# A change to a kernel

A Trainium2 kernel in raw Bass. Each change is traced through the code before it is run; then its result is given, and at the end why.

## The inputs

From the reference program:

~~~python
D_MODEL = 1024
BATCH = 1
SEQ = 256
DEPTH = 2
GRID_W = 64
CTX_LEN = 256
N_MIXERS = 4
BLOCK = 128
WINDOW = 128
WIN_HEADS = 16
WIN_KV = 4
WIN_HD = 64
AX_HEADS = 8
AX_KV = 2
AX_HD = 128
ML_HEADS = 4
ML_DK = 128
ML_DV = 256
ML_CHUNK = 128
D_FF = 2816
ROPE_THETA = 10000.0
EPS = 1e-6
NEG = -1e30
DEPTH_2 = 1
HEAD_DIM = 64
N_NSA_HEADS = 8
N_NSA_KV = 2
NSA_GROUP = N_NSA_HEADS // N_NSA_KV
N_FOX_HEADS = 8
D_NSA = N_NSA_HEADS * HEAD_DIM
D_FOX = N_FOX_HEADS * HEAD_DIM
D_MIX = D_NSA + D_FOX
D_KV = N_NSA_KV * HEAD_DIM
D_PROJ = D_NSA + 6 * D_KV + 3 * N_NSA_HEADS + 3 * D_FOX + N_FOX_HEADS
CMP_BLOCK = 32
CMP_STRIDE = 16
CMP_HIDDEN = 128
SEL_BLOCK = 64
SEL_TOPK = 16
WINDOW_2 = 512
Q_BLOCK = 128
N_EXPERTS = 32
TOP_K = 4
D_FF_2 = D_MODEL
SWIGLU_LIMIT = 7.0
SWIGLU_ALPHA = 1.702
PLE_DIM = 256
NEG_2 = -1e30
FORCED_SCORE = 1e9
_drawn_inputs = setup_inputs
def setup_inputs(seed=0):
    out = dict(first_inputs(seed))
    for name, value in second_inputs(seed + 1).items():
        if name != "x":
            out[name + "_2"] = value
    return out
def setup_inputs(seed=0):
    import zlib
    import numpy as np
    out = dict(_drawn_inputs(seed))
    spreads = {}
    factors = {'win_q_norm': 4.206,
     'win_k_norm': 3.993,
     'win_sink': 8.0,
     'pe_cmp_k_2': 3.532,
     'b_router_2': 3.022,
     'b_up_2': 8.0,
     'b_down_2': 8.0,
     'ln_ple_2': 150.082,
     'ln_f_2': 22.85}
    for name, (base, spread) in spreads.items():
        noise = np.random.default_rng([zlib.crc32(name.encode()), seed]).standard_normal(out[name].shape)
        drawn = base * np.exp(spread * noise) if base else spread * noise
        out[name] = jnp.asarray(drawn.astype(out[name].dtype))
    for name, factor in factors.items():
        out[name] = (out[name] * factor).astype(out[name].dtype)
    return out
~~~

## The kernel

This version passes the check below. Parts that the changes do not touch are left out, as marked.

~~~python
from contextlib import ExitStack
import numpy as np
import concourse.bass as bass
from concourse import mybir
F32 = mybir.dt.float32
F32R = mybir.dt.float32r
I32 = mybir.dt.int32
ALU = mybir.AluOpType
ACT = mybir.ActivationFunctionType
AX_X = mybir.AxisListType.X
P = 128
D = 1024
KC = D // P
T = 256
TT = 2 * T
# ... lines 16 to 34 left out
CELL = 2048
CELLS = 6
HALVES = 12
MCELLS = HALVES
# ... lines 39 to 42 left out
for _name, _w in [("cond", 16), ("norm_mix", 16), ("norm_ffn", 16), ("ada_b", 96), ("conv", 264), ("sc_conv", 24),
# ... lines 44 to 51 left out
for _name, _w in [("ident", 128), ("mean", 128), ("head_mean", 128), ("rot", 128), ("before", 128), ("tri", 128),
                  ("ones", 128), ("slot", 128), ("pair", 32), ("band", 1024), ("cos", 256), ("sin", 256)]:
# ... lines 54 to 59 left out
    TAB2[_name] = (_n, _w)
    _n += _w
NTAB2 = _n
DENSE = dict(ada=(1, 48), qkv=(1, 6), win_out=(1, 4), up0=(2, 11), down0=(1, 11), sc_in=(1, 12), sc_out=(1, 4),
             up1=(2, 11), down1=(1, 11), w_in=(1, 11), cmp=(1, 2), w_out=(1, 4), w_ple=(1, 1), gate=(1, 4))
# ... lines 65 to 75 stand in the diff
    for name, (times, items) in DENSE.items():
        plan[name] = dict(times=times, items=items, first=[], source=source, split=split)
        source += times * items
        if name in SPLIT_STAGES:
            split += times * items
    plan["moe"] = dict(first=[])
    for name, base, items in RUNS:
        times = plan[name].get("times", 1)
        if name in ("moe", "w_ple"):
            at = 0
        where = [(at + k) % CELLS for k in range(items)]
        for k, c in enumerate(where):
            same = [x for x in range(items) if where[x] == c]
            n = same.index(k)
            plan[name]["first"].append(dict(cell=c, landed=16 * (loads[c] + n + 1), more=16 * len(same),
                                            before=(name, base + k - CELLS, 0) if n else last[c],
                                            again=(name, base + k - CELLS, 0) if n else (name, base + same[-1], -1)))
        for k, c in enumerate(where):
            loads[c] += times if name != "moe" else 0
            last[c] = (name, base + k, times - 1)
        at = (at + items) % CELLS
    return plan, source
SPLIT_STAGES = ("qkv", "up0", "sc_in", "up1", "w_in", "w_out", "gate")
PLAN, DENSE_ITEMS = plan_weights()
ROUTE_EXP = 5
ROUTE_CHOSEN = 9
H_UPDATES = dict(win_out=8, down0=16, sc_out=24, down1=32, w_out=40, moe=48, ple=56)
NORMS = [dict(T=TT, shift=True, ready=None), dict(T=T, shift=True, ready=H_UPDATES["win_out"]),
         dict(T=T, shift=True, ready=H_UPDATES["down0"]), dict(T=T, shift=True, ready=H_UPDATES["sc_out"]),
         dict(T=T, shift=False, ready=H_UPDATES["down1"], gain="ln1"),
         dict(T=T, shift=False, ready=None, gain="gn", groups=2),
         dict(T=T, shift=False, ready=H_UPDATES["w_out"], gain="ln2"),
# ... lines 108 to 119 left out
def build(nc, wdense, wmoe, small_d, tab_d, tab2_d, x_d, ctx_d, p_d, wg_d, wr_d, bup_d, bdown_d, out_d):
    with ExitStack() as stack:
# ... lines 122 to 125 left out
        ring = sb("ring", [P, MCELLS * CELL])
        ring_at = nc.sbuf_base - MCELLS * CELL * 4
        hT = sb("hT", [P, KC, TT])
        aT_ = sb("aT", [P, KC * TT])
        aT_at = nc.sbuf_base - KC * TT * 4
        A = sb("A", [P, 11264])
        A_at = nc.sbuf_base - 11264 * 4
        W = sb("W", [P, 3072])
        sq = sb("sq", [P, 2, TT])
        rstd = sb("rstd", [P, TT])
# ... lines 136 to 146 left out
        ps = stack.enter_context(nc.psum_tensor("ps", [P, 8, 512], F32))
        def vec(name, a=0, b=None):
            o, w = SMALL[name]
            return small[:, o + a:o + (w if b is None else b)]
# ... lines 151 to 153 left out
        ident = table("ident")
        aT = aT_[:].rearrange("p (c t) -> p c t", c=KC)
        aL = aT_[:, 0:KC * T].rearrange("p (c t) -> p c t", c=KC)
        landed = [sem(f"weights_landed{c}") for c in range(CELLS)]
        consts_in = sem("consts_in")
        h_in = sem("h_in")
        conds_ready = sem("conds_ready")
        ada_out, ada_copied, ada_turned = sem("ada_out"), sem("ada_copied"), sem("ada_turned")
        mod_ready = sem("mod_ready")
# ... lines 163 to 167 left out
        wd_hi = placed("wd_hi", ring_at + 4 * CELLS * CELL, 2 * CELL)[:].rearrange("p (b k n) -> p b k n", b=2, k=KC)
        wd_lo = placed("wd_lo", ring_at + 4 * (CELLS + 2) * CELL, 2 * CELL)[:].rearrange("p (b k n) -> p b k n", b=2, k=KC)
        aT_hi = placed("aT_hi", aT_at, KC * TT)[:].rearrange("p (c t) -> p c t", c=KC)
        aT_lo = placed("aT_lo", ring_at + 4 * (CELLS + 4) * CELL, KC * TT)[:].rearrange("p (c t) -> p c t", c=KC)
        aL_hi = placed("aL_hi", ring_at + 4 * (CELLS + 4) * CELL, KC * T)[:].rearrange("p (c t) -> p c t", c=KC)
        aL_lo = placed("aL_lo", ring_at + 4 * (CELLS + 5) * CELL, KC * T)[:].rearrange("p (c t) -> p c t", c=KC)
        split_hi, split_lo = sem("split_hi"), sem("split_lo")
        def cell(c):
            return ring[:, c * CELL:(c + 1) * CELL].rearrange("p (k n) -> p k n", k=KC)
        def has_landed(e, name, k, i=0):
            x = PLAN[name]["first"][k]
            e.wait_ge(landed[x["cell"]], i * x["more"] + x["landed"])
            return cell(x["cell"])
        def split_count(name, k, i=0):
            return PLAN[name]["split"] + i * PLAN[name]["items"] + k + 1
        def may_split(e, name, k, i=0):
            if k >= 2:
                e.wait_ge(*used(name, k - 2, i))
            elif not isinstance(i, int):
                e.wait_ge(*used(name, PLAN[name]["items"] - 1, i - 1))
            elif name != SPLIT_STAGES[0]:
                last = SPLIT_STAGES[SPLIT_STAGES.index(name) - 1]
                e.wait_ge(*used(last, PLAN[last]["items"] - 1, PLAN[last]["times"] - 1))
        def modulated(g):
            return 3 + 2 * (g + 1) + sum(v % 6 in (1, 4) for v in range(g + 1))
# ... lines 193 to 201 stand in the diff
        vall = A[:, 7168:8192].rearrange("p (t d) -> p t d", t=4)
        winPT = [A[:, 8192 + 1024 * b:9216 + 1024 * b].rearrange("p (k q) -> p k q", k=4) for b in range(2)]
        winL = [x.rearrange("p (h s k) -> p h s k", h=2, s=2) for x in (W[:, 0:2048], A[:, 2048:4096])]
        rope_tmp = A[:, 8192:8704].rearrange("p (b t) -> p b t", b=2)
        rt = A[:, 9216:10240].rearrange("p (b t) -> p b t", b=2)
        ff = A[:, 0:FC * TT]
        qk_proj, qk_sq, qk_ss, qk_root = sem("qk_proj"), sem("qk_sq"), sem("qk_ss"), sem("qk_root")
        qk_inv, qk_scaled, qk_rot, qk_rope = sem("qk_inv"), sem("qk_scaled"), sem("qk_rot"), sem("qk_rope")
        qk_width = lambda t: TT if t < 2 else T
        qk_bank = lambda t: ps[:, (0, 1, 5)[t % 3], 0:qk_width(t)]
        v_proj, v_ready, kd_ready = sem("v_proj"), sem("v_ready"), sem("kd_ready")
        att_s, att_l, att_nm = sem("att_s"), sem("att_l"), sem("att_nm")
        att_e, att_inv, att_p, att_t = sem("att_e"), sem("att_inv"), sem("att_p"), sem("att_t")
        att_pt, att_o, att_out = sem("att_pt"), sem("att_o"), sem("att_out")
        wo_out = sem("wo_out")
        ffs = [{k: sem(f"ffn{L}_{k}") for k in ("up", "center", "shift", "silu", "act", "fed", "down")} for L in range(2)]
# ... lines 218 to 224 stand in the diff
        def sc_buf(kind, b):
# ... lines 226 to 232 stand in the diff
                return dict(win_out=wo_out, sc_in=sc_proj, sc_out=sc_out)[name], 2 * k + 2
            if name in ("up0", "up1"):
                return ffs[int(name[-1])]["up"], i * 22 + 2 * k + 2
            if name in ("down0", "down1"):
                S = ffs[int(name[-1])]
                return (S["fed"], k + 1) if k < 10 else (S["down"], KC)
            if name == "w_in":
                return (tm_proj, {2: 1, 9: 2, 10: 3}[k]) if k in (2, 9, 10) else \
                    (in_proj, 2 * (k + 1) if k < 2 else 2 * k)
            if name == "cmp":
                return cmp_proj, k + 1
            if name == "w_out":
# ... lines 245 to 247 left out
            if name == "gate":
# ... lines 249 to 267 left out
        st_rows = [hT[:, :, T:TT], A[:, 8512:8512 + KC * T].rearrange("p (c t) -> p c t", c=KC)]
        L2 = W[:, 0:2048].rearrange("p (b s k) -> p b s k", b=4, s=2)
        PT2 = W[:, 2048:3072].rearrange("p (b k) -> p b k", b=2)
# ... lines 271 to 281 left out
        def up_cells(k):
            return ring[:, k * CELL:(k + 2) * CELL].rearrange("p (q k h n) -> p k h q n", q=2, k=4, h=2)
        def down_cells(k):
            return ring[:, k * CELL:(k + 2) * CELL].rearrange("p (h k n) -> p k h n", h=2, k=4)
# ... lines 286 to 311 left out
        b_up = W[:, 0:16 * PASSES]
        b_down = W[0:NE, 2048:3072]
        b_raw = W[0:2 * NE, 1024:2048]
# ... lines 315 to 331 left out
        moe = {k: sem("moe_" + k) for k in MOE_SEMS}
# ... lines 333 to 361 left out
        def _(sp):
            def load(name, k, i, replaced):
                p = PLAN[name]
                c = p["first"][k]["cell"]
                if replaced is not None:
                    sp.wait_ge(*free(*replaced))
                sp.dma_start(ring[:, c * CELL:(c + 1) * CELL], wdense[p["source"] + k + i * p["items"]]).then_inc(landed[c], 16)
            def stream(name):
                p = PLAN[name]
                for k in range(p["items"]):
                    load(name, k, 0, p["first"][k]["before"])
                if p["times"] > 1:
                    with sp.Fori(1, p["times"]) as i:
                        for k in range(p["items"]):
                            _, item, ago = p["first"][k]["again"]
# ... lines 377 to 387 stand in the diff
            sp.wait_ge(ffs[1]["down"], KC)
            sp.dma_start(tab2[:], tab2_d).then_inc(tab2_in, 16)
            stream("cmp")
            stream("w_out")
            sp.wait_ge(b_o, 32)
# ... lines 393 to 396 left out
            sp.dma_start(hT[:, 0:2, T:TT], p_d).then_inc(p_in, 16)
            def load_cell(k, e):
                sp.dma_start(ring[:, k * CELL:(k + 1) * CELL], wmoe[ORDER[k] + e * MCELLS]).then_inc(moe_landed[k], 16)
            def expert_weights():
                for k in range(MCELLS):
                    if k < CELLS:
                        sp.wait_ge(*free(*PLAN["moe"]["first"][k]["before"]))
                    elif k == CELLS:
# ... lines 405 to 426 left out
            stream("w_ple")
            stream("gate")
# ... lines 429 to 432 left out
        def _(pool):
            def dup_keys():
                for t in range(2):
                    pool.wait_ge(qk_rope, 3 * (t + 1))
                    for g in range(2 * t, 2 * t + 2):
                        for half in range(2):
                            pool.tensor_copy(kd[64 * half:64 * half + 64, g * TT:(g + 1) * TT],
# ... lines 440 to 473 left out
            stage2()
        @block.scalar
        def _(act):
            def consts():
                act.dma_start(small[:], small_d).then_inc(consts_in, 16)
# ... lines 479 to 487 stand in the diff
                act.activation(unread[:, column:column + 1], table("ones", 0, 1), function)
            def round_item(name, k, i=0):
                w = has_landed(act, name, k, i)
                may_split(act, name, k, i)
                act.activation(wd_hi[:, k % 2], w, ACT.Copy).then_inc(split_hi, 1)
            def first_items():
                for g in range(FIRST_GROUPS):
                    ada_copy(g)
                for k in range(2):
                    round_item("qkv", k)
            def norm(n, src=None, before=lambda: None):
# ... lines 499 to 501 left out
                for c in range(KC):
                    if x["ready"]:
                        act.wait_ge(h_updated, x["ready"] - (0 if n == 8 else (KC - 1 - c)))
                    if c >= 2:
                        act.wait_ge(norm_sum, 8 * n + c - 1)
# ... lines 507 to 512 stand in the diff
                    for c in range(KC):
                        for s in range(Tn // T):
                            act.wait_ge(norm_scaled, x["scaled0"] + c * (Tn // T) + s + 1)
                            cols = slice(s * T, (s + 1) * T)
                            shift = dict(bias=mod[:, 48 * layer + 24 * which + c, s:s + 1]) if x["shift"] else {}
                            act.activation((aT_hi if Tn == TT else aL_hi)[:, c, cols], sq[:, c % 2, cols] if Tn == TT else aL[:, c, :],
                                           ACT.Identity if x["shift"] else ACT.Copy, **shift).then_inc(norm_hi, 1)
            def window_qkv():
# ... lines 521 to 525 left out
                for t in range(10):
# ... lines 527 to 532 left out
                    if t in (1, 2, 3, 5):
                        round_item("qkv", {1: 2, 2: 3, 3: 4, 5: 5}[t])
# ... lines 535 to 538 left out
                    if t in QKV_GROUPS:
                        ada_copy(QKV_GROUPS[t])
                root(9)
            def win_attention():
                def exps(c):
                    for b in range(2):
# ... lines 545 to 550 left out
                        act.activation(st[:, 12 + 2 * b:14 + 2 * b], st[:, 4 + 2 * b:6 + 2 * b], ACT.Exp,
                                       bias=vec("sink", 2 * c + b, 2 * c + b + 1)).then_inc(att_e, 1)
# ... lines 553 to 563 left out
                for c in range(10):
# ... lines 565 to 570 left out
                    if c - 1 in ATT_GROUPS:
                        ada_copy(ATT_GROUPS[c - 1])
            def ffn(L, Tn):
                S = ffs[L]
                bring_in(ACT.Silu, L)
                with act.Fori(0, 2) as i:
                    for j in range(11):
# ... lines 578 to 584 left out
                        act.activation(ffn_buf(2, b, Tn), ffn_buf(0, b, Tn), ACT.Silu).then_inc(S["silu"], 1)
# ... lines 586 to 590 left out
            def short_conv():
                for n in range(KC):
                    b = n % 2
                    for k in sc_due(n):
                        round_item("sc_in", k)
# ... lines 596 to 600 left out
                    act.activation(sc_buf(2, b), sc_buf(1, b), ACT.Copy, scale=vec("sc_conv", 8 + n, 9 + n)).then_inc(sc_center, 1)
            def block2_in():
                for f in range(16):
                    for k in w_in_due(f):
                        round_item("w_in", k)
# ... lines 606 to 620 left out
                round_item("w_in", 10)
# ... lines 622 to 701 left out
            def ple():
                for n in range(KC):
                    if n in (2, 4):
                        round_item("gate", n // 2 + 1)
# ... lines 706 to 708 left out
                    act.activation(sq[:, n % 2, 0:T], ps[:, n % 4, T:TT], ACT.Sigmoid).then_inc(ple_sig, 1)
            consts()
            act.wait_ge(h_in, 32)
            act.wait_ge(mod_ready, 1)
# ... lines 713 to 715 left out
            for k in range(2):
                round_item("up0", k)
            norm(1)
            ffn(0, T)
            for k in range(2):
                round_item("sc_in", k)
            norm(2)
            short_conv()
            for k in range(2):
                round_item("up1", k)
            norm(3)
            ffn(1, T)
            for k in range(2):
                round_item("w_in", k)
# ... lines 730 to 734 left out
            for k in range(2):
                round_item("w_out", k)
            act.wait_ge(b_out, 8)
            norm(5, oT2)
            for k in range(2, 4):
                round_item("w_out", k)
# ... lines 741 to 745 left out
            for k in range(2):
                round_item("gate", k)
# ... lines 748 to 750 left out
        @block.vector
        def _(dve):
            def constants():
                dve.memset(conds, 0.0).then_inc(conds_ready, 1)
# ... lines 755 to 762 stand in the diff
                    n = 8 * g + 4 * a
                    dve.tensor_tensor(mod[:, n:n + 4, :], ps[:, 7, 0:16].rearrange("p (b a s) -> p a b s", b=4, a=2)[:, a],
                                      vec("ada_b", n, n + 4).unsqueeze(2).broadcast_to([P, 4, 2]), ALU.add).then_inc(mod_ready, 1)
                if g % 6 in (1, 4):
                    layer, which = g // 6, g % 6 // 4
                    gain = vec(("norm_mix", "norm_ffn")[which], 8 * layer, 8 * layer + 8)
                    dve.wait_ge(mod_ready, modulated(g) - 1)
                    dve.scalar_tensor_tensor(out=ag[:, 2 * layer + which], in0=mod[:, 8 * g:8 * g + 8, :], scalar=1.0,
                                             in1=gain.unsqueeze(2).broadcast_to([P, 8, 2]),
                                             op0=ALU.add, op1=ALU.mult).then_inc(mod_ready, 1)
            def split_item(name, k, i=0):
                dve.wait_ge(split_hi, split_count(name, k, i))
                dve.tensor_tensor(wd_lo[:, k % 2], cell(PLAN[name]["first"][k]["cell"]), wd_hi[:, k % 2].bitcast(F32),
                                  ALU.subtract).then_inc(split_lo, 1)
            def invert(n):
                cols = slice(0, NORMS[n]["T"] * NORMS[n]["groups"])
                dve.wait_ge(norm_root, n + 1)
                dve.reciprocal(rstd[:, cols], rstd[:, cols]).then_inc(norm_inv, 1)
            def norm(n, src=None):
# ... lines 782 to 784 left out
                def scaled(c, s):
                    return sq[:, c % 2, s * T:(s + 1) * T] if Tn == TT else aL[:, c, :]
                def scale(c, s):
                    gain = ag[:, n, c, s:s + 1] if n < 4 else vec(x["gain"], c, c + 1)
                    r = c * G // KC if G > 1 else s
                    if Tn == TT and c >= 2:
# ... lines 791 to 794 left out
                def split(c, s):
                    hi, lo = ((aT_hi, aT_lo) if Tn == TT else (aL_hi, aL_lo))
                    hi, lo = hi[:, c, s * T:(s + 1) * T].bitcast(F32), lo[:, c, s * T:(s + 1) * T]
                    dve.wait_ge(norm_hi, x["split0"] + c * S + s + 1)
                    if x["shift"]:
                        dve.scalar_tensor_tensor(out=lo, in0=scaled(c, s), scalar=mod[:, 48 * (n // 2) + 24 * (n % 2) + c, s:s + 1], in1=hi,
# ... lines 801 to 807 stand in the diff
                        if c < KC:
                            scale(c, s)
                    for s in range(S):
                        if c >= 1 and x["split"]:
                            split(c - 1, s)
            def window_qkv():
                def rope(t):
# ... lines 815 to 822 left out
                    dve.tensor_tensor(dst, dst, rope_tmp[:, b, :], ALU.add).then_inc(qk_rope, 1)
                for t in range(10):
                    b = t % 2
                    if t in (1, 2, 4, 6):
                        split_item("qkv", {1: 2, 2: 3, 4: 4, 6: 5}[t])
# ... lines 828 to 830 left out
                    dst, gain = (kn[:, t, :], vec("k_gain")) if t < 2 else (qall[:, t - 2, :], qg[:])
# ... lines 832 to 835 left out
                    if t - 1 in QKV_GROUPS:
                        modulation(QKV_GROUPS[t - 1])
                rope(9)
            def win_attention():
                def scores(c):
# ... lines 841 to 844 left out
                    for b in range(2):
                        dve.memset(st[:, 30:31], 0.0)
                        for s in range(2):
                            dve.tensor_tensor_reduce(winL[c % 2][:, b, s, :], ps[:, 2 * b + s, :], table("band", s * TT, (s + 1) * TT), 1.0, -3e38,
                                                     ALU.add, ALU.max, st[:, 2 * b + s:2 * b + s + 1]).then_inc(att_l, 1)
                        dve.wait_ge(att_l, 4 * c + 2 * b + 2)
                        dve.tensor_scalar(st[:, 4 + 2 * b:6 + 2 * b], st[:, 2 * b:2 * b + 2], vec("sink", 2 * c + b, 2 * c + b + 1), -1.0,
                                          ALU.max, ALU.mult).then_inc(att_nm, 1)
                def sums(c):
                    st = stats[:, 32 * (c % 2):32 * (c % 2) + 32]
                    dve.wait_ge(att_e, 6 * c + 6)
                    dve.tensor_tensor(st[:, 16:20], st[:, 8:12], st[:, 12:16], ALU.add).then_inc(att_inv, 1)
# ... lines 857 to 863 left out
                for c in range(9):
# ... lines 865 to 868 left out
                    if c - 2 in ATT_GROUPS:
                        modulation(ATT_GROUPS[c - 2])
            def residual(signal, Tn, gate):
                for n in range(KC):
                    dve.wait_ge(signal, n + 1)
                    for s in range(Tn // T):
                        dst = hT[:, n, s * T:(s + 1) * T]
                        y = ps[:, n, s * T:(s + 1) * T]
                        dve.scalar_tensor_tensor(out=dst, in0=y, scalar=mod[:, gate + n, s:s + 1], in1=dst,
                                                 op0=ALU.mult, op1=ALU.add).then_inc(h_updated, 1)
            def ffn(L, Tn, after):
                S = ffs[L]
                with dve.Fori(0, 2) as i:
                    for j in range(11):
                        jj, b = i * 11 + j, j % 2
                        for s in range(2):
# ... lines 885 to 887 left out
                            dve.scalar_tensor_tensor(out=c[:, :, 1:T], in0=y[:, :, 0:T - 1],
                                                     scalar=conv(L, 0, s)[:, bass.ds(jj, 1)], in1=c[:, :, 1:T],
                                                     op0=ALU.mult, op1=ALU.add).then_inc(S["shift"], 1)
                            dve.wait_ge(S["shift"], jj * 4 + 2 * s + 1)
                            dve.scalar_tensor_tensor(out=c[:, :, 0:T - 1], in0=y[:, :, 1:T],
                                                     scalar=conv(L, 2, s)[:, bass.ds(jj, 1)], in1=c[:, :, 0:T - 1],
                                                     op0=ALU.mult, op1=ALU.add).then_inc(S["shift"], 1)
                        if j + 2 < 11:
                            split_item(f"up{L}", j + 2, i)
                    with dve.If(i < 1):
                        for k in range(2):
                            split_item(f"up{L}", k, i + 1)
                for k in range(2):
                    split_item(after, k)
                residual(S["down"], Tn, 48 * L + 40)
            def short_conv():
                for n in range(KC):
                    b = n % 2
                    for k in sc_due(n):
                        split_item("sc_in", k)
                    w = lambda tap: vec("sc_conv", 8 * tap + n, 8 * tap + n + 1)
# ... lines 909 to 916 left out
                    dve.scalar_tensor_tensor(out=o[:, 1:T], in0=cu[:, 0:T - 1], scalar=w(0), in1=o[:, 1:T],
                                             op0=ALU.mult, op1=ALU.add).then_inc(sc_shift, 1)
                    dve.wait_ge(sc_shift, 2 * n + 1)
                    dve.scalar_tensor_tensor(out=o[:, 0:T - 1], in0=cu[:, 1:T], scalar=w(2), in1=o[:, 0:T - 1],
                                             op0=ALU.mult, op1=ALU.add).then_inc(sc_shift, 1)
# ... lines 922 to 927 left out
            def block2_in():
# ... lines 929 to 942 left out
                dve.tensor_tensor(as2(0), z, vec("b_fg").unsqueeze(1).broadcast_to([P, 2, 8]), ALU.add).then_inc(gate_x, 1)
# ... lines 944 to 952 left out
            def attention2():
                PER = 84
                with dve.Fori(0, 2) as i:
# ... lines 956 to 961 left out
                    def scores(u):
                        b, kind = u % 4, u % 4
# ... lines 964 to 985 left out
                    def sums(u):
                        b, kind = u % 4, u % 4
# ... lines 988 to 1001 left out
                        for s in range(2):
# ... lines 1003 to 1006 left out
                            else:
                                gate = gates[:, s, bass.ds(i * 12 + 3 * (u // 4) + kind, 1)]
                                dve.tensor_scalar(Lu, Lu, inv, gate, ALU.mult, ALU.mult).then_inc(b_p, 1)
# ... lines 1010 to 1015 left out
            def plain_residual(signal, src, value=lambda n: n + 1):
                for n in range(KC):
                    dve.wait_ge(signal, value(n))
                    dve.tensor_tensor(hT[:, n, 0:T], src(n), hT[:, n, 0:T], ALU.add).then_inc(h_updated, 1)
            def route():
# ... lines 1021 to 1046 left out
                for s in range(2):
                    step(dve.tensor_tensor_reduce(ew[:, s, :], ew[:, s, :], chosen[:, s, :], 1.0, 0.0, ALU.mult, ALU.add, rst[:, 2 + s:3 + s]))
# ... lines 1049 to 1056 left out
                step(dve.scalar_tensor_tensor(out=pos[:, :, 0:NE], in0=ps[:, 5, 0:2 * NE].rearrange("p (s n) -> p s n", s=2),
                                              scalar=1.0, in1=chosen, op0=ALU.add, op1=ALU.mult))
# ... lines 1059 to 1062 left out
                step(dve.tensor_scalar(pos[:, :, 0:NE], pos[:, :, 0:NE], -1.0, None, ALU.add))
                own()
            def spill():
# ... lines 1066 to 1072 left out
                step(dve.scalar_tensor_tensor(out=key, in0=key, scalar=-1.0, in1=table("slot", 0, groups), op0=ALU.add, op1=ALU.subtract))
                for r in range(LATER):
                    step(dve.tensor_scalar(later[:, :, r * NE:(r + 1) * NE], pos[:, :, 0:NE], float(-CAP * (r + 1)), None, ALU.add))
# ... lines 1076 to 1082 left out
                for s in range(2):
                    step(dve.tensor_tensor(left[:, s, 0:groups], later[:, s, 0:groups], done, ALU.add))
                for j in range(SPILL):
                    step(dve.tensor_scalar(mine, key, first8[:, j:j + 1], None, ALU.is_equal))
                    own()
                    step(dve.tensor_tensor(mine_e, mine[:, 0:NE], mine[:, NE:2 * NE], ALU.add))
                    own()
                    step(dve.tensor_tensor(mine_e, mine_e, mine[:, 2 * NE:3 * NE], ALU.add))
                    own()
                    step(dve.tensor_tensor_reduce(junk[:, 0:NE], mine_e, table("slot", 0, NE), 1.0, 0.0, ALU.mult, ALU.add, spill_f[:, j:j + 1]))
                    for s in range(2):
                        own()
                        step(dve.tensor_tensor_reduce(junk, mine, later[:, s, 0:groups], 1.0, 0.0, ALU.mult, ALU.add, pos[:, s, NE + j:NE + j + 1]))
                        own()
                        step(dve.tensor_tensor_reduce(junk[:, 0:NE], mine_e, wt[:, s, 0:NE], 1.0, 0.0, ALU.mult, ALU.add, wt[:, s, NE + j:NE + j + 1]))
# ... lines 1098 to 1101 left out
                    step(dve.tensor_reduce(b_up[:, 16 * (NE + j):16 * (NE + j + 1)], by_expert, AX_X, ALU.add))
                    own()
                dve.tensor_copy(spill_e[:], spill_f).then_inc(spill_ready, 1)
            def experts(M):
# ... lines 1106 to 1110 left out
                def one(p, e):
# ... lines 1112 to 1118 left out
                    for j in range(2):
# ... lines 1120 to 1122 left out
                        dve.tensor_tensor(m_gl[:, j].rearrange("p c h n -> p (c h) n"), ps[:, 6 + j, :].rearrange("p (c n) -> p c n", c=8),
                                          b_up[:, bass.ds(e * 16 + 8 * j, 8)].unsqueeze(2).broadcast_to([P, 8, CAP]),
                                          ALU.add).then_inc(moe["glu"], 1)
# ... lines 1126 to 1129 left out
                        dve.scalar_tensor_tensor(out=m_up[:, j], in0=l, scalar=1.0, in1=g, op0=ALU.add, op1=ALU.mult).then_inc(moe["glu"], 1)
# ... lines 1131 to 1143 left out
            def ple():
                for n in range(KC):
                    if n in (2, 4):
                        split_item("gate", n // 2 + 1)
                    dve.wait_ge(ple_sig, n + 1)
                    dve.tensor_tensor(W[:, (n % 2) * T:(n % 2 + 1) * T], ps[:, n % 4, 0:T], sq[:, n % 2, 0:T], ALU.mult).then_inc(ple_x, 1)
# ... lines 1150 to 1166 stand in the diff
            ffn(0, T, "sc_in")
            dve.wait_ge(h_updated, H_UPDATES["down0"])
            norm(2)
            short_conv()
            dve.wait_ge(h_updated, H_UPDATES["sc_out"])
            norm(3)
            ffn(1, T, "w_in")
            dve.wait_ge(h_updated, H_UPDATES["down1"])
# ... lines 1175 to 1179 left out
            for k in range(2):
                split_item("w_out", k)
            norm(5, oT2)
            for k in range(2, 4):
                split_item("w_out", k)
            plain_residual(w_out_done, lambda n: ps[:, n, 0:T])
            dve.wait_ge(h_updated, H_UPDATES["w_out"])
# ... lines 1187 to 1192 left out
            for k in range(2):
                split_item("gate", k)
# ... lines 1195 to 1200 left out
        def _(pe):
# ... lines 1202 to 1207 left out
            def split_tile(out, name, k, half, a_hi, a_lo, signal, i=0):
                x = NORMS[dict(qkv=0, up0=1, sc_in=2, up1=3, w_in=4, w_out=5, gate=7)[name]]
# ... lines 1210 to 1226 left out
                        tokens = slice(s * P, (s + 1) * P)
                        pe.matmul(out, a_hi[:, c, tokens], wd_hi[:, b, c, :], start=(c == 0), stop=False)
                        pe.matmul(out, a_hi[:, c, tokens], wd_lo[:, b, c, :], start=False, stop=False)
                        mm = pe.matmul(out, a_lo[:, c, tokens], wd_hi[:, b, c, :], start=False, stop=(c == KC - 1))
                mm.then_inc(signal, 1)
# ... lines 1232 to 1251 stand in the diff
                norm_sums(0)
                for g in range(FIRST_GROUPS):
                    ada(g)
                    ada_turn(g)
            def norm_sums(n):
                x = NORMS[n]
                Tn, G = x["T"], x["groups"]
                for c in range(KC):
                    pe.wait_ge(norm_sq, 8 * n + c + 1)
                    g = c * G // KC
                    pe.matmul(ps[:, x["bank"], g * T:g * T + Tn], table("mean"), sq[:, c % 2, 0:Tn],
# ... lines 1263 to 1268 stand in the diff
                def square_sum(t):
                    pe.wait_ge(qk_sq, t + 1)
                    if t >= 2:
                        pe.wait_ge(qk_root, t - 1)
                    pe.matmul(ps[:, 2 + t % 2, 0:qk_width(t)], table("head_mean"), sq[:, t % 2, 0:qk_width(t)], start=True, stop=True).then_inc(qk_ss, 1)
# ... lines 1274 to 1280 left out
                for t, (item, half) in enumerate(order):
# ... lines 1282 to 1284 left out
                    split_tile(qk_bank(t), "qkv", item, half, aT_hi[:, :, 0:qk_width(t)], aT_lo[:, :, 0:qk_width(t)], qk_proj)
                    if t == 1:
                        split_tokens([ps[:, 6 + s // 2, (s % 2) * 256:(s % 2) * 256 + 256] for s in range(4)],
                                     "qkv", 1, aT_hi, aT_lo, v_proj)
# ... lines 1289 to 1292 left out
                    if t - 1 in QKV_GROUPS:
                        ada_turn(QKV_GROUPS[t - 1])
                    if t in QKV_GROUPS:
                        if t == 2:
                            pe.wait_ge(v_ready, 4)
                        ada(QKV_GROUPS[t])
# ... lines 1299 to 1301 left out
            def win_attention():
                def scores(c):
# ... lines 1304 to 1306 left out
                    for s in range(2):
                        for b in range(2):
                            half = slice(64 * b, 64 * b + 64)
                            mm = pe.matmul(ps[:, 2 * b + s, :], qall[half, c, s * P:(s + 1) * P], kd[half, g * TT:(g + 1) * TT],
                                           start=True, stop=True)
                    mm.then_inc(att_s, 1)
                def transposes(c):
                    for b in range(2):
                        for s in range(2):
# ... lines 1316 to 1319 left out
                            for k in range(4):
                                mm = pe.transpose(ps[:, 4 + s, k * P:(k + 1) * P], winL[c % 2][:, b, s, k * P:(k + 1) * P], ident)
# ... lines 1322 to 1336 left out
                for c in range(8):
# ... lines 1338 to 1341 left out
                    if c - 1 in ATT_GROUPS:
                        ada_turn(ATT_GROUPS[c - 1])
                    transposes(c)
                    if c in ATT_GROUPS:
                        ada(ATT_GROUPS[c])
# ... lines 1347 to 1352 left out
            def ffn(L, Tn, a_hi, a_lo):
# ... lines 1354 to 1362 left out
                for j in range(11):
                    c = PLAN[f"down{L}"]["first"][j]["cell"]
                    has_landed(pe, f"down{L}", j)
                    w = ring[:, c * CELL:(c + 1) * CELL].rearrange("p (k n) -> p k n", k=2)
                    for k in range(2):
                        kk = 2 * j + k
                        pe.wait_ge(S["act"], kk + 1)
                        for n in range(KC):
                            mm = pe.matmul(ps[:, n, 0:Tn], w[:, k, n * P:(n + 1) * P], act[:, kk, 0:Tn],
                                           start=(kk == 0), stop=(kk == FC - 1))
                            if kk == FC - 1:
# ... lines 1374 to 1376 left out
            def short_conv():
                for n in range(24):
                    m, kind = n // 3, n % 3
                    if m >= 2 and kind == 0:
                        pe.wait_ge(sc_mix, m - 1)
                    split_tile(ps[:, 3 * (m % 2) + kind, 0:T], "sc_in", n // 2, n % 2, aL_hi, aL_lo, sc_proj)
# ... lines 1383 to 1396 left out
                        split_tile(ps[:, f % 4, 0:T], "w_in", item, half, aL_hi, aL_lo, in_proj)
# ... lines 1398 to 1403 left out
            def compress2():
# ... lines 1405 to 1417 left out
                for k in range(2):
                    pe.wait_ge(cmp_act, k + 1)
                    pe.transpose(ps[:, k, T:T + BLOCKS], hid_rows[:, k, :], ident[0:BLOCKS, 0:BLOCKS]).then_inc(cmp_turned, 1)
                pe.wait_ge(cmp_hid, 2)
                pe.matmul(ps[:, 2, 0:BLOCKS], vec("w_cmp2_k"), hid[:, 0, 0:BLOCKS], start=True, stop=True).then_inc(cmp_out, 1)
# ... lines 1423 to 1426 left out
            def attention2():
                pe.wait_ge(cmp_ready, 2)
                pe.wait_ge(tm_copied, 3)
                with pe.Fori(0, 2) as i:
                    def scores(u):
                        h, kind, b, st = u // 4 % 2, u % 4, u % 4, st_rows[u // 8]
# ... lines 1433 to 1460 left out
                    def outputs(u):
                        h, kind, b, st = u // 4 % 2, u % 4, u % 2, st_rows[u // 8]
# ... lines 1463 to 1482 left out
            def route():
# ... lines 1484 to 1488 left out
                for i in range(4):
                    for k in range(4):
                        c = (i % 2) * 4 + k
                        mm = pe.transpose(ps[:, 1 + i, k * P:(k + 1) * P], aL[:, c, (i // 2) * P:(i // 2 + 1) * P], ident)
# ... lines 1493 to 1499 left out
            def turn_weights():
                pe.wait_ge(bias_in, 48)
                for c in range(8):
                    q, h, gl = c // 4, c // 2 % 2, c % 2
                    at = q * 512 + gl * 256 + h * P
                    mm = pe.transpose(ps[:, 6, c * 2 * NE:(c + 1) * 2 * NE], b_raw[:, at:at + P], ident[0:2 * NE, 0:2 * NE])
                mm.then_inc(bias_out, 1)
                pe.wait_ge(route_w, 1)
                for s in range(2):
                    mm = pe.transpose(ps[0:NE, 7, s * P:(s + 1) * P], wt_flat[:, s * NE:(s + 1) * NE], ident)
# ... lines 1510 to 1516 left out
            def experts(M):
                landings = 16 * PASSES * M
                def gather(first=False):
                    for c in range(KC):
                        for s in range(2):
                            mm = pe.matmul(ps[:, 5, c * CAP:(c + 1) * CAP], xt[:, s, c * P:(c + 1) * P], oh[:, s, :],
                                           start=(s == 0), stop=(s == 1))
                            if first and c == 0 and s == 0:
                                mm.then_inc(moe["oht"], 1)
                    mm.then_inc(moe["gather"], 1)
                def pairs(bank, x, k, p, slot, w, first, last):
                    for half in range(2):
                        pe.wait_ge(moe_landed[slot + half], landings + 16 * p + 16)
                    for c in range(4):
                        for h in range(2):
                            mm = pe.matmul(ps[h * CAP:(h + 1) * CAP, bank, :], x[:, k + c, :], w[:, c, h],
                                           start=(first and c == 0), stop=(last and c == 3))
# ... lines 1534 to 1543 left out
                def one(p, e):
                    pe.wait_ge(moe["xg"], since(M, "xg") + p + 1)
                    pe.wait_ge(moe["y"], since(M, "y") + p + 1)
                    for j in range(2):
                        for kh in range(2):
                            slot = 4 * j + 2 * kh
                            pairs(4 + j, xg, 4 * kh, p, slot, up_cells(slot), kh == 0, kh == 1)
                    combine(p)
                    for j in range(2):
                        pe.wait_ge(moe["u"], since(M, "u") + p * 2 + j + 1)
                        for c in range(4):
                            mm = pe.transpose(ps[:, 6 + j, c * P:(c + 1) * P], u[:, j, c * P:(c + 1) * P], ident)
# ... lines 1556 to 1560 left out
                    for s in range(2):
                        mm = pe.transpose(ps[:, 6, s * P:(s + 1) * P], ohw[:, s, :], ident)
                    mm.then_inc(moe["oht"], 1)
                    for kh in range(2):
                        pe.wait_ge(moe["act"], since(M, "act") + p * 2 + kh + 1)
                        slot = 8 + 2 * kh
                        pairs(4, m_act, 4 * kh, p, slot, down_cells(slot), kh == 0, kh == 1)
# ... lines 1568 to 1576 left out
            def ple():
                pe.wait_ge(p_in, 16)
                c = PLAN["w_ple"]["first"][0]["cell"]
                has_landed(pe, "w_ple", 0)
                wp = ring[:, c * CELL:(c + 1) * CELL].rearrange("p (k n) -> p k n", k=2)
                for n in range(KC):
                    if n >= 4:
                        pe.wait_ge(ple_x, n - 3)
                    for k in range(2):
                        pe.matmul(ps[:, n % 4, 0:T], wp[:, k, n * P:(n + 1) * P], hT[:, k, T:TT], start=(k == 0), stop=(k == 1))
                    split_tile(ps[:, n % 4, T:TT], "gate", n // 2, n % 2, aL_hi, aL_lo, ple_proj)
            pe.wait_ge(consts_in, 32)
            first_groups()
            window_qkv()
            win_attention()
            pe.wait_ge(att_out, 8)
            project("win_out", aL, T, wo_out)
            norm(1)
            ffn(0, T, aL_hi, aL_lo)
            norm(2)
            short_conv()
            norm(3)
            ffn(1, T, aL_hi, aL_lo)
            norm(4)
# ... lines 1601 to 1604 left out
            for n in range(KC):
                split_tile(ps[:, n, 0:T], "w_out", n // 2, n % 2, aL_hi, aL_lo, w_out_done)
# ... lines 1607 to 1615 left out
def _cells(w, kc=KC):
    n = w.shape[1] // (CELL // kc)
    return w.reshape(kc, P, n, CELL // kc).transpose(2, 1, 0, 3).reshape(n, P, CELL)
def _down_cells(w):
    return w.reshape(-1, 2, P, D).transpose(0, 2, 1, 3).reshape(-1, P, CELL)
# ... lines 1621 to 1623 left out
def _tables():
# ... lines 1625 to 1629 left out
    put("ident", i == j)
# ... lines 1631 to 1637 left out
    put("pair", np.arange(P)[:, None] % NE == np.arange(NE)[None, :])
    band = np.zeros((P, 2, TT), np.float32)
# ... lines 1640 to 1661 left out
def lay_out(i):
# ... lines 1663 to 1666 left out
    put("cond", np.stack([_chunks(i["c"]), _chunks(i["c_ctx"])], axis=2).reshape(P, -1))
# ... lines 1668 to 1689 left out
    w_in = i["w_in_2"][0]
    cut = np.cumsum([0, 512, 128, 128, 128, 128, 128, 128, 24, 512, 512, 512, 8])
    col = {n: w_in[:, a:b] for n, a, b in zip("qn kc vc ks vs kw vw gn qf kf vf ff".split(), cut, cut[1:])}
    streamed = [
# ... lines 1694 to 1698 left out
        i["w_cmp1_k_2"][0].reshape(16, P, P).transpose(1, 0, 2).reshape(1, P, CELL),
        i["w_cmp1_v_2"][0].reshape(16, P, P).transpose(1, 0, 2).reshape(1, P, CELL),
# ... lines 1701 to 1705 left out
    up = i["w_up_2"][0].reshape(NE, 2, 4, P, 2, 4, 256).transpose(0, 5, 1, 3, 2, 4, 6).reshape(NE, 8, P, CELL)
    down = i["w_down_2"][0].reshape(NE, 2, 4, P, 2, 512).transpose(0, 1, 4, 3, 2, 5).reshape(NE, 4, P, CELL)
    moe = np.concatenate([up, down], axis=1).reshape(NE * HALVES, P, CELL)
# ... lines 1709 to 1729 left out
~~~

## The check

Each version is built for the chip and then run in the instruction-level simulator with its race detector on. The run must end, and the outputs must be finite and agree with the reference within bounds. A version can fail by a data race, a semaphore race, a deadlock, NaN or inf, wrong values, a read of memory that it has not written, or a refusal by the build. The simulator fills memory that was never written with NaN and refuses most reads of bytes that still belong to an earlier tile.

## Change 1, to the kernel above

~~~diff
--- before.py
+++ after.py
@@ -65,11 +65,12 @@
 GROUP = 4
 GROUPS = 12
 FIRST_GROUPS = 2
-QKV_GROUPS = {2: 2, 4: 3, 6: 4, 8: 5}
-ATT_GROUPS = {0: 6, 1: 7, 2: 8, 3: 9, 4: 10, 5: 11}
-RUNS = [("ada", 0, 8), ("qkv", 0, 4), ("ada", 8, 4), ("qkv", 4, 2), ("ada", 12, 36), ("win_out", 0, 4), ("up0", 0, 11),
-        ("down0", 0, 11), ("sc_in", 0, 12), ("sc_out", 0, 4), ("up1", 0, 11), ("down1", 0, 11), ("w_in", 0, 11),
-        ("cmp", 0, 2), ("w_out", 0, 4), ("moe", 0, CELLS), ("w_ple", 0, 1), ("gate", 0, 4)]
+QKV_GROUPS = {4: 2, 8: 3}
+ATT_GROUPS = {0: 4, 2: 5, 3: 6, 5: 7, 6: 8}
+NORM_GROUPS = {1: 9, 2: 10, 3: 11}
+RUNS = [("ada", 0, 8), ("qkv", 0, 6), ("ada", 8, 28), ("win_out", 0, 4), ("ada", 36, 4), ("up0", 0, 11),
+        ("down0", 0, 11), ("ada", 40, 4), ("sc_in", 0, 12), ("sc_out", 0, 4), ("ada", 44, 4), ("up1", 0, 11), ("down1", 0, 11),
+        ("w_in", 0, 11), ("cmp", 0, 2), ("w_out", 0, 4), ("moe", 0, CELLS), ("w_ple", 0, 1), ("gate", 0, 4)]
 def plan_weights():
     plan, last, loads, at = {}, [None] * CELLS, [0] * CELLS, 0
     source = split = 0
@@ -193,9 +194,9 @@
         def wait(e, s, value):
             if not isinstance(value, int) or value > 0:
                 e.wait_ge(s, value)
-        conds = A[:, 10240:10240 + KC * 32].rearrange("p (k n) -> p k n", k=KC)
-        ada_rows = A[:, 10496:11008]
-        add_halves = A[:, 11008:11012]
+        conds = W[:, 2048:2048 + KC * 34].rearrange("p (k n) -> p k n", k=KC)
+        ada_rows = W[:, 2320:2832]
+        add_parts = W[:, 2832:2836]
         qall = A[:, 0:2048].rearrange("p (c t) -> p c t", c=8)
         kn = A[:, 4096:5120].rearrange("p (c t) -> p c t", c=2)
         kd = A[:, 5120:7168]
@@ -218,7 +219,7 @@
         sc_proj, sc_c, sc_cu, sc_center = sem("sc_proj"), sem("sc_c"), sem("sc_cu"), sem("sc_center")
         sc_shift, sc_mix, sc_out = sem("sc_shift"), sem("sc_mix"), sem("sc_out")
         def ffn_buf(kind, b, Tn):
-            o = (kind * 2 + b) * TT
+            o = (kind * 2 + b) * T
             return W[:, o:o + Tn]
         def conv(L, tap, s):
             return vec("conv", (L * 3 + tap) * 2 * FC + s * FC, (L * 3 + tap) * 2 * FC + (s + 1) * FC)
@@ -226,7 +227,7 @@
             return W[:, (kind * 2 + b) * T:(kind * 2 + b + 1) * T]
         def used(name, k, i):
             if name == "ada":
-                return ada_out, k // GROUP + 1
+                return ada_out, k // 2 + 1
             if name == "qkv":
                 return (v_proj, 1) if k == 1 else (qk_proj, 2 * max(k, 1))
             if name in ("win_out", "sc_in", "sc_out"):
@@ -377,11 +378,14 @@
                             load(name, k, i, (name, item, i + ago))
             sp.dma_start(hT[:, :, 0:T], x_d).then_inc(h_in, 16)
             sp.dma_start(hT[:, :, T:TT], ctx_d).then_inc(h_in, 16)
-            for name, base, items in RUNS[:5]:
+            def run(name, base, items):
                 for k in range(base, base + items):
                     load(name, k, 0, PLAN[name]["first"][k]["before"])
-            for name in ("win_out", "up0", "down0", "sc_in", "sc_out", "up1", "down1"):
-                stream(name)
+            for name, base, items in RUNS[:RUNS.index(("w_in", 0, 11))]:
+                if PLAN[name]["times"] > 1:
+                    stream(name)
+                else:
+                    run(name, base, items)
             sp.dma_start(gw[:, 0], wg_d).then_inc(gw_in, 16)
             sp.dma_start(gw[:, 1], wr_d).then_inc(gw_in, 16)
             stream("w_in")
@@ -479,9 +483,9 @@
                 act.dma_start(tab[:], tab_d).then_inc(consts_in, 16)
                 act.wait_ge(consts_in, 32)
                 act.wait_ge(conds_ready, 1)
-                act.activation(conds[:, :, 0:2], vec("cond").rearrange("p (k s) -> p k s", k=KC), ACT.Silu).then_inc(conds_ready, 1)
+                act.activation(conds[:, :, 2:4], vec("cond").rearrange("p (k s) -> p k s", k=KC), ACT.Silu).then_inc(conds_ready, 1)
             def ada_copy(g):
-                act.wait_ge(ada_out, g + 1)
+                act.wait_ge(ada_out, 2 * g + 2)
                 wait(act, ada_turned, g)
                 act.activation(ada_rows, ps[:, 7, :], ACT.Copy).then_inc(ada_copied, 1)
             def bring_in(function, column):
@@ -507,6 +511,8 @@
                     act.activation(sq[:, c % 2, 0:Tn], src[:, c, 0:Tn], ACT.Square).then_inc(norm_sq, 1)
                 act.wait_ge(norm_sum, 8 * n + 8)
                 act.activation(rstd[:, 0:Tn * G], ps[:, x["bank"], 0:Tn * G], ACT.Sqrt, bias=eps[:, 0:1], scale=float(G)).then_inc(norm_root, 1)
+                if n in NORM_GROUPS:
+                    ada_copy(NORM_GROUPS[n])
                 before()
                 if x["split"]:
                     layer, which = n // 2, n % 2
@@ -755,8 +761,7 @@
                 dve.memset(eps[:], EPS).then_inc(mod_ready, 1)
                 dve.wait_ge(consts_in, 32)
                 dve.tensor_scalar(qg[:], vec("q_gain"), QSCALE, None, ALU.mult).then_inc(mod_ready, 1)
-                halves = ident.rearrange("p (a k m) -> p a k m", a=2, k=2)[:, :, :, 0:2]
-                dve.tensor_tensor(add_halves.rearrange("p (a s) -> p a s", a=2), halves[:, :, 0], halves[:, :, 1], ALU.add).then_inc(mod_ready, 1)
+                dve.tensor_reduce(add_parts, ident.rearrange("p (t m) -> p m t", t=4)[:, 0:4], AX_X, ALU.add).then_inc(mod_ready, 1)
             def modulation(g):
                 dve.wait_ge(ada_turned, g + 1)
                 for a in range(2):
@@ -801,7 +806,11 @@
                                                  op0=ALU.add, op1=ALU.subtract).then_inc(norm_lo, 1)
                     else:
                         dve.tensor_tensor(lo, scaled(c, s), hi, ALU.subtract).then_inc(norm_lo, 1)
-                invert(n)
+                if n > 0:
+                    invert(n)
+                if n in NORM_GROUPS:
+                    modulation(NORM_GROUPS[n])
+                    dve.wait_ge(mod_ready, modulated(NORM_GROUPS[n]))
                 dve.wait_ge(norm_inv, n + 1)
                 for c in range(KC + 1):
                     for s in range(S):
@@ -1150,17 +1159,18 @@
                     dve.wait_ge(ple_x, n + 1)
                     dve.tensor_tensor(hT[:, n, 0:T], W[:, (n % 2) * T:(n % 2 + 1) * T], hT[:, n, 0:T], ALU.add).then_inc(h_updated, 1)
             constants()
+            invert(0)
             for g in range(FIRST_GROUPS):
                 modulation(g)
-            split_item("qkv", 0)
             dve.wait_ge(mod_ready, modulated(FIRST_GROUPS - 1))
             norm(0)
+            split_item("qkv", 0)
             split_item("qkv", 1)
             window_qkv()
             win_attention()
             for k in range(2):
                 split_item("up0", k)
-            dve.wait_ge(mod_ready, modulated(GROUPS - 1))
+            dve.wait_ge(mod_ready, modulated(max(ATT_GROUPS.values())))
             residual(wo_out, T, 16)
             dve.wait_ge(h_updated, H_UPDATES["win_out"])
             norm(1)
@@ -1232,20 +1242,22 @@
             def ada(g):
                 if g:
                     pe.wait_ge(mod_ready, modulated(g - 1))
-                first = PLAN["ada"]["first"][GROUP * g:GROUP * (g + 1)]
-                for x in first:
-                    pe.wait_ge(landed[x["cell"]], x["landed"])
-                pairs = [ring[:, x["cell"] * CELL:(x["cell"] + 2) * CELL].rearrange("p (q k n) -> p k q n", q=2, k=KC) for x in first[::2]]
-                for k in range(4):
-                    for t in range(4):
-                        kk = 4 * (t % 2) + k
-                        mm = pe.matmul(ps[32 * t:32 * t + 32, 7, :], conds[:, kk, :], pairs[t // 2][:, kk], start=(k == 0), stop=(k == 3))
-                mm.then_inc(ada_out, 1)
+                for a in range(2):
+                    pair = PLAN["ada"]["first"][GROUP * g + 2 * a:GROUP * g + 2 * a + 2]
+                    for x in pair:
+                        pe.wait_ge(landed[x["cell"]], x["landed"])
+                    c = pair[0]["cell"]
+                    w = ring[:, c * CELL:(c + 2) * CELL].rearrange("p (q k n) -> p k q n", q=2, k=KC)
+                    for k in range(2):
+                        for t in range(4):
+                            mm = pe.matmul(ps[32 * t:32 * t + 32, 7, :], conds[:, 2 * t + k, 2 - 2 * a:34 - 2 * a], w[:, 2 * t + k],
+                                           start=(a == 0 and k == 0), stop=(a == 1 and k == 1))
+                    mm.then_inc(ada_out, 1)
             def ada_turn(g):
                 pe.wait_ge(ada_copied, g + 1)
                 pe.wait_ge(mod_ready, 3)
                 for b in range(4):
-                    mm = pe.matmul(ps[:, 7, 4 * b:4 * b + 4], ada_rows[:, b * P:(b + 1) * P], add_halves, start=True, stop=True)
+                    mm = pe.matmul(ps[:, 7, 4 * b:4 * b + 4], ada_rows[:, b * P:(b + 1) * P], add_parts, start=True, stop=True)
                 mm.then_inc(ada_turned, 1)
             def first_groups():
                 pe.wait_ge(conds_ready, 2)
@@ -1263,6 +1275,9 @@
                               start=(c % (KC // G) == 0), stop=(c % (KC // G) == KC // G - 1)).then_inc(norm_sum, 1)
             def norm(n):
                 norm_sums(n)
+                if n in NORM_GROUPS:
+                    ada(NORM_GROUPS[n])
+                    ada_turn(NORM_GROUPS[n])
                 if not NORMS[n]["split"]:
                     pe.wait_ge(norm_scaled, NORMS[n]["scaled"])
             def window_qkv():
~~~

### Trace

1. Hunks in order.
 - QKV_GROUPS, ATT_GROUPS and a new NORM_GROUPS re-time ada groups 2 to 11. RUNS reorders the loads.
 - conds (34 columns per chunk), ada_rows and add_parts move from A to W[2048:2836].
 - ffn_buf stride goes from TT to T.
 - `used("ada")` becomes k // 2 + 1.
 - SP loads by run.
 - The Silu goes to conds[:, :, 2:4]. ada_copy waits 2g + 2, and norm() in act copies a group.
 - DVE: a tensor_reduce builds add_parts. norm() gains modulation, invert(0) moves earlier, split_item("qkv", 0) moves later, and the wait before the first residual is lowered.
 - PE: ada() accumulates two pairs in bank 7, and norm() runs ada and ada_turn.

2. Does the packed ada compute the same rows? conds takes 8 × 34 = 272 floats, 2048 to 2320; ada_rows ends at 2832 and add_parts at 2836, inside 3072. For a=0 the stationary columns are 2:34, so the condition lands in rows 32t+0,1. For a=1 they are 0:32, so it lands in rows 32t+2,3; the other columns come from the memset and are zero. Chunks 2t+k cover 0 to 7. add_parts[p, m] sums ident[p, 32t+m] over t, with m = 2a+s, which is the (b a s) layout that modulation reads. Values agree.

3. Are the accumulation flags right? Each t writes its own 32-partition quadrant of bank 7. `start` is set only at a=0, k=0, once per quadrant. The Trainium skill's PSUM page says the clear covers bank × quadrants written, so neighbouring t do not disturb each other, and a=1 adds to rows already written. Closed.

4. Counts. Item k belongs to group k//4, pair (k%4)//2, ordinal k//2 + 1: item 0 gives 1, item 11 gives 6, item 47 gives 24. The copy of group 11 waits 24. mod_ready still gets eps, qg and add_parts as 1, 2, 3. These match.

5. Are pairs adjacent in the ring? ada 0-7 start at cell 0, leaving 2; qkv 0-5 use 2,3,4,5,0,1. ada 8 starts at 2, and 28 items leave 0. win_out 0-3; ada 36 at 4,5,0,1; up0 starts at 2, down0 at 1, leaving 0. ada 40 at 0-3; sc_in at 4; sc_out 4,5,0,1; ada 44 at 2-5; up1 at 0. Every ada pair starts on an even cell, so c+1 never wraps. `first` is appended in item order, as indexed.

6. Can the loads deadlock in window_qkv? At t=4 PE runs ada(2), whose items 8-11 replace qkv 0-3. If `free` for qkv 3 meant qk_proj 6, t=5 would be needed first. `free` itself is not printed. The passing order had ada 16,17 replace qkv 4,5 while ada(4) ran at t=6, before qk_proj 10, so a split cell must be released by its split. Item 3 is split by DVE at t=2. At t=8 items 12,13 replace qkv 4,5, split by t=6. No cycle.

7. Norm phases. SP queues ada 36-39, then up0 0,1 into cells 2,3 after win_out 2,3, which PE finishes without DVE. up0 2-5 replace ada 36-39, released by ada(9) in norm(1). ada 40-43 replace down0 5-8, and sc_in 0,1 replace down0 9,10, before the residual. ada 44-47 replace sc_in 10,11 and sc_out 0,1, and up1 0,1 replace sc_out 2,3. In norm(1) the chain is: act root, PE ada, act ada_copy(9), PE turn, DVE modulation(9), then scaling. No arm waits on a later one.

8. Attention schedule: ada(8) at c=6, PE turn at 7, act copy at 7, DVE modulation at 8, all within loops of 8, 10 and 9. Groups 5 and 6 are consecutive, at c=2,3: ada(6) waits modulation(5), done at DVE c=4, independent of ada(6).

9. Bank 7 in norm(1). The residual reads bank 7 last. norm_sums c=7 needs norm_sq, and act takes that square only after h_updated reaches `ready`, so the read is over before ada(9). Could the norm's own bank be 7? Its line is left out. The c=0 sum may issue after h_updated = ready − 7, when bank 7 is still to be read, so in passing code a bank of 7 would collide. Afterwards the ffn's matmuls follow the scaling and splits, which follow modulation on DVE.

10. Are modulation values ready in time? The residual with gate 16 uses group 2. norm(1) uses 3 and 4. Gate 40 uses 5. norm(2) uses 6 and 7. Gate 64 uses 8. norm(3) uses 9 and 10. Gate 88 uses 11. All are computed before use, and the lowered wait covers group 8.

11. W lifetime. winL[0] ends at 2048. ffn_buf kinds 0-2 now end at 1536, and both ffn calls use Tn = T. The printed sc_buf kinds 1 and 2 end at 1536; the remaining kinds are left out, and kind 3 would still end at 2048. PT2 and b_down come after group 11.

12. norm(0): PE sums before ada, act roots before first_items, so invert(0) can finish before modulation(0). Act rounds qkv 0,1 without needing DVE's splits, so moving split_item("qkv", 0) later blocks nobody.

13. `if t == 2: pe.wait_ge(v_ready, 4)` sits under `if t in QKV_GROUPS`, whose keys are now 4 and 8, so the wait is dead. v_proj filled banks 6 and 7 at t=1, and ada(2) overwrites bank 7 at t=4. Is the v copy ordered otherwise? The copy's lines and PE's four lines before ada_turn are left out. In the passing code the copies had to precede act's ada_copy(2) at t=2 or DVE's modulation(2) at t=3, or that code would hang. By t=4 PE must consume later squares for square_sum and also scaled tiles, and those come from the same in-order engines after the copies. The exact lag is not printed, so this stays the open point, leaning closed.

14. Forecast: placement, counts and cycles hold. The riskiest access is ada(2) writing bank 7 without v_ready. The line expected to order it is `pe.wait_ge(qk_sq, t + 1)` in square_sum for a tile later than the copies. If that lag is shorter than assumed, the first failure would be a data race on bank 7.

Verdict before the run: it passes the check (chance of passing: 69 in 100).

### Result

The version failed with a data race.

~~~text
PsumBankConflict: PSUM bank conflict (core 0): PE WRITE(ps) and the earlier DVE READ(ps) both use PSUM bank 7, partitions 0-31, and nothing orders them: the earlier instruction is DVE instruction #258 and engine PE is only synchronized with DVE instructions through #256.
Prior Instruction I-3707 : DVE TensorTensor out=[dt.float32@mod_set+136:[[192, 128], [1, 8]]] in=[dt.float32@ps_set+3586:[[4096, 128], [4, 4], [1, 2]], dt.float32@small_set+116:[[754, 128], [1, 4], [0, 2]]] op=AluOpType.add  update:S[mod_ready]++1
Current Instruction I-7342 :  PE Matmult wait:S[weights_landed3]>=128 out=[dt.float32@ps_set+3584:[[4096, 128], [1, 256]]] in=[dt.float32@aT_set:[[4096, 128], [1, 256]], dt.float32@ring_set+6272:[[24576, 128], [1, 128]]] start_tensor_calc=True stop_tensor_calc=False tile_size=(128, 128) tile_position=(0, 0) 
~~~

## Trying a fix

DVE #258 writes `mod_set+136`, column 68 = 8·8 + 4, from `ps_set+3586`: the a=1 add of `modulation(8)`, reading bank 7. The PE matmul writes `ps_set+3584` from `ring_set+6272`, cell 3 plus 128, with `landed[3]` at 128: output 7 of `project("win_out", ...)`. The new `ATT_GROUPS` entry `6: 8` puts `modulation(8)` in DVE's last turn, c=8. PE then waits only for `att_out` 8, which likely reaches back to DVE's last `sums`, #256, just before the two adds. The old last group, `5: 11`, was read one turn earlier. PE must wait for `mod_ready` to reach `modulated(8)` = 3 + 18 + 3 = 24 before the projection. Moving the group would disturb the new schedule. In the norms, DVE's scaling follows `modulation`, so the later FFN and convolution matmuls are already ordered.

~~~diff
--- before.py
+++ after.py
@@ -1606,4 +1606,5 @@
             win_attention()
             pe.wait_ge(att_out, 8)
+            pe.wait_ge(mod_ready, modulated(max(ATT_GROUPS.values())))
             project("win_out", aL, T, wo_out)
             norm(1)
~~~

The count 24 is reached only by the second add of `modulation(8)`, so every bank 7 read precedes the projection. No cycle is added: `ada_turn(8)` stands in PE's c=7 turn, before the wait, and ScalarE's copy needs no projection. The remaining risk lies in phases that the stop hid: groups 9 to 11 inside the norms, whose banks, W buffers and load releases rest partly on lines left out. That leaves moderate doubt. Chance of passing: 80 in 100.

The patched version passed the check.

The run confirms that PE lacked an order after `modulation(8)` and that the new wait closes no cycle; the patched version was not run on a chip. The patch cures the fault. It orders more than the fault needs, because outputs 0 to 6 of the projection, in other banks, now wait too. A wait just before output 7 would be narrower, but the body of `project` is left out. That #256 belongs to `sums` stays a guess.

## Why change 1 failed

The deciding rule is in the message, and the Trainium skill's PSUM page agrees: accesses by two engines to one bank and quadrant need ordering. Before the change DVE's trip c=8 still followed the last group's read; which wait covered that read is not printed. On a chip the values could come out wrong, or the collision error be raised, if `modulation(8)` ran late; not run.

The trace in hindsight. Step 8 stopped short. It placed "DVE modulation at 8, all within loops of 8, 10 and 9" and checked only that each call happens. It did not ask who next writes bank 7 or what makes PE wait for that read. Step 10 holds for the values, since the lowered wait does cover group 8 for DVE's own reads, but that wait stands on DVE and says nothing about PE's next write to bank 7. Step 9 began bank 7's history at the residual and skipped the projection before it.

Printed code pointed to the gap: after `pe.wait_ge(att_out, 8)` PE goes straight to `project("win_out", aL, T, wo_out)`, whose outputs the residual reads from banks 0 to 7. The next `ada`, which would wait on `mod_ready`, comes in `norm(1)`. The lines that signal `att_out` and the end of PE's `win_attention` are left out, so it is the message that settles that the wait for 8 does not cover the read.

Step 13's concern, the now dead `v_ready` wait, was not the reported fault. The patched version has the same dead wait and passed. Step 14 therefore named the wrong access as the riskiest: it had the right bank but the wrong pair of accesses, and the verdict that the version passes was false.

To carry over. When work that borrows a PSUM bank is moved, find the next access to that bank by another engine and the wait, or chain of waits, that orders it after the borrowed bank's last read. A wait on the reader's own engine does not do so alone.
